# A change to a kernel

A Trainium2 kernel in Tile for eight cores. Each change is traced through the code before it is run; then its result is given, and at the end why.

## The inputs

From the reference program:

~~~python
D_MODEL = 1024
BATCH = 1
SEQ = 256
DEPTH = 2
HEAD_DIM = 64
N_GROUPS = 4
GROUP_WIDTH = D_MODEL // N_GROUPS
GROUP_HEADS = GROUP_WIDTH // HEAD_DIM
MIX_WIDTH = N_GROUPS * GROUP_WIDTH
IN_COLS = 9 * GROUP_WIDTH
MOBA_BLOCK = 256
MOBA_TOPK = 3
MOBA_QCHUNK = 16
DILATED_CFGS = ((128, 1), (512, 4), (2048, 16))
BAND = 128
CONV_WIDTH = 31
FFN_CONV_WIDTH = 3
D_FF = 2816
N_MEM = 256
ROPE_THETA = 10000.0
EPS = 1e-6
ATTN_SCALE = HEAD_DIM ** -0.5
kernel_name = 'hybrid_moba_dilated_conformer_block'
_drawn_inputs = setup_float32
def setup_float32(seed: int = 0) -> dict:
    key = jax.random.key(0)
    ks = jax.random.split(key, 24)
    f32 = jnp.float32
    def nrm(k, shape, scale):
        return jax.random.normal(k, shape, f32) * scale
    def gain(k, shape):
        return 1.0 + 0.02 * jax.random.normal(k, shape, f32)
    return {
        'x': nrm(ks[0], (BATCH, SEQ, D_MODEL), 1.0),
        'mem': nrm(ks[1], (BATCH, N_MEM, D_MODEL), 1.0),
        'norm_mix': gain(ks[2], (DEPTH, D_MODEL)),
        'w_in': nrm(ks[3], (DEPTH, D_MODEL, IN_COLS), D_MODEL ** -0.5),
        'q_norm_a': gain(ks[4], (DEPTH, HEAD_DIM)),
        'k_norm_a': gain(ks[5], (DEPTH, HEAD_DIM)),
        'q_norm_b': gain(ks[6], (DEPTH, HEAD_DIM)),
        'k_norm_b': gain(ks[7], (DEPTH, HEAD_DIM)),
        'q_norm_m': gain(ks[8], (DEPTH, HEAD_DIM)),
        'k_norm_m': gain(ks[9], (DEPTH, HEAD_DIM)),
        'mem_norm': gain(ks[10], (DEPTH, D_MODEL)),
        'w_mem_kv': nrm(ks[11], (DEPTH, D_MODEL, 2 * GROUP_WIDTH), D_MODEL ** -0.5),
        'conv_w': nrm(ks[12], (DEPTH, CONV_WIDTH, GROUP_WIDTH), CONV_WIDTH ** -0.5),
        'conv_b': nrm(ks[13], (DEPTH, GROUP_WIDTH), 0.02),
        'conv_ln_g': gain(ks[14], (DEPTH, GROUP_WIDTH)),
        'conv_ln_b': nrm(ks[15], (DEPTH, GROUP_WIDTH), 0.02),
        'w_conv_out': nrm(ks[16], (DEPTH, GROUP_WIDTH, GROUP_WIDTH), GROUP_WIDTH ** -0.5),
        'out_norm': gain(ks[17], (DEPTH, MIX_WIDTH)),
        'w_out': nrm(ks[18], (DEPTH, MIX_WIDTH, D_MODEL), MIX_WIDTH ** -0.5),
        'norm_ffn': gain(ks[19], (DEPTH, D_MODEL)),
        'w_up': nrm(ks[20], (DEPTH, D_MODEL, 2 * D_FF), D_MODEL ** -0.5),
        'ffn_conv_w': nrm(ks[21], (DEPTH, FFN_CONV_WIDTH, 2 * D_FF), FFN_CONV_WIDTH ** -0.5),
        'ffn_conv_b': nrm(ks[22], (DEPTH, 2 * D_FF), 0.02),
        'w_down': nrm(ks[23], (DEPTH, D_FF, D_MODEL), D_FF ** -0.5),
    }
def setup_float32(seed=0):
    import zlib
    import numpy as np
    out = dict(_drawn_inputs(seed))
    spreads = {}
    factors = {'q_norm_a': 7.508,
     'k_norm_a': 6.61,
     'q_norm_b': 7.186,
     'k_norm_b': 6.813,
     'q_norm_m': 5.41,
     'k_norm_m': 5.119,
     'mem_norm': 3.676,
     'conv_ln_g': 4.91,
     'conv_ln_b': 5.162,
     'out_norm': 2.747,
     'norm_ffn': 3.852,
     'ffn_conv_b': 3.697}
    for name, (base, spread) in spreads.items():
        noise = np.random.default_rng([zlib.crc32(name.encode()), seed]).standard_normal(out[name].shape)
        drawn = base * np.exp(spread * noise) if base else spread * noise
        out[name] = __import__('jax').numpy.asarray(drawn.astype(out[name].dtype))
    for name, factor in factors.items():
        out[name] = (out[name] * factor).astype(out[name].dtype)
    return out
def setup_inputs():
    return {k: jnp.asarray(v).astype(jnp.bfloat16) for k, v in setup_float32(0).items()}
~~~

## The kernel

This version passes the check below. Parts that the changes do not touch are left out, as marked.

~~~python
import numpy as np
import ml_dtypes
from concourse import mybir
import concourse.bass as bass
AF = mybir.ActivationFunctionType
ALU = mybir.AluOpType
AX = mybir.AxisListType
ET = mybir.EngineType
f32 = mybir.dt.float32
f16 = mybir.dt.float16
bf = mybir.dt.bfloat16
GROUPS = [list(range(8))]
EPS = 1e-6
NEG = -1e30
LNEXP = "natural_log_exp_and_others"
SILU = "silu_and_others"
GAINS = ("q_norm_a", "k_norm_a", "q_norm_b", "k_norm_b", "q_norm_m", "k_norm_m")
CLAMP = -43.0
DIAG = (22, 31)
def input_shard_spec():
    return {"mem": (None, ("core_a", "core_b", "hbm"), None)}
def _tables():
# ... lines 23 to 43 left out
def kernel(tc, ins, outs):
    nc = tc.nc
    V, S, P, T, D = nc.vector, nc.scalar, nc.gpsimd, nc.tensor, nc.sync
# ... lines 47 to 58 left out
    def dma(out, in_, eng=None):
        i = (eng or D).dma_start(out=out, in_=in_)
        for g in gate[0] or ():
            tc.add_manual_dep(i.ins, g.ins.name, mybir.DependencyInfo(mybir.DependencyClass.Sync, mybir.DependencyReason.DATA), reason="order")
        return i
# ... lines 64 to 66 left out
    with tc.sbuf_pool(name="sb", bufs=1) as sb, tc.psum_pool(name="pp", bufs=1) as pp, \
            tc.manual_schedule(engines={ET.PE, ET.DVE, ET.Activation, ET.Pool}):
        cnt = [0]
        def ps(bank, shape, dt=f32):
            cnt[0] += 1
            n = int(np.prod(shape[1:]))
            t = pp.tile([128, 512 if dt == f32 else 1024], dt, name=f"bank{bank}_{cnt[0]}", tag=f"bank{bank}")
            v = t[0 : shape[0], 0:n]
            if len(shape) == 3:
                v = v.rearrange("p (a b) -> p a b", a=shape[1])
            elif len(shape) == 4:
                v = v.rearrange("p (a b c) -> p a b c", a=shape[1], b=shape[2])
            return v
        def st(shape, dt, name):
            cnt[0] += 1
            return sb.tile(shape, dt, name=f"{name}_{cnt[0]}")
        def sc(shape, dt, name, bufs=1):
            cnt[0] += 1
            return sb.tile(shape, dt, name=f"{name}_{cnt[0]}", tag=name, bufs=bufs)
        def bank_group():
            first = []
            def mm(out, lhsT, rhs, stop=False):
                i = T.matmul(out, lhsT, rhs, start=not first, stop=stop, skip_group_check=True)
                first.append(i)
                return i
            return mm
        def bc_mid(ap, k):
            return ap.unsqueeze(1).to_broadcast([ap.shape[0], k, ap.shape[1]])
        def bc_in(ap, n):
            return ap.unsqueeze(2).to_broadcast([ap.shape[0], ap.shape[1], n])
        act = S.activation
# ... lines 98 to 120 left out
        def load_self(l, parts=1, engs=(None, None)):
            n = 8 // parts
            for h in range(parts):
                for j in range(4):
                    src = (selfcol, selfcol + 256, memcol + 2048, selfcol + 512)[j]
                    dma(w4[l][:, n * h : n * h + n, 64 * j : 64 * j + 64],
                        ins["w_in"][l][128 * n * h : 128 * n * (h + 1), bass.ds(src, 64)].rearrange("(k p) c -> p k c", p=128), engs[h])
        def load_kv(l, js=range(2)):
            for j in js:
                dma(wkv[l][:, :, 64 * j : 64 * j + 64],
                    ins["w_mem_kv"][l][:, bass.ds(memcol + 256 * j, 64)].rearrange("(k p) c -> p k c", p=128))
        def load_conv(l, js=range(3)):
            for j in js:
                if j == 2:
                    dma(wco[l][:], ins["w_conv_out"][l].rearrange("(k p) c -> p k c", p=128))
                    continue
                dma(wcv[l][:, 4 * j : 4 * j + 4, :],
                    ins["w_in"][l][512 * j : 512 * j + 512, 1536:2048].rearrange("(k p) c -> p k c", p=128))
        def load_out_conv(l):
            dma(woc[l][:], ins["w_out"][l][512:768, :].rearrange("(k p) c -> p k c", p=128))
        def load_out(l, part):
            w = ins["w_out"][l]
            if part < 2:
                dma(wo[l][0:64, 4 * part : 4 * part + 4, :], w[256 * part : 256 * part + 256, :].rearrange("(k p) c -> p k c", p=64))
            else:
                dma(wo[l][64:128, 0:4, :], w[768:1024, :].rearrange("(k p) c -> p k c", p=64))
        def load_up(l, j):
            dma(wup[l][:, :, 352 * j : 352 * j + 352],
                ins["w_up"][l][:, bass.ds(pid * 352 + 2816 * j, 352)].rearrange("(k p) c -> p k c", p=128))
        def load_fr():
            for gv in range(2):
                c = bass.ds(pid * 352 + 2816 * gv, 352)
                dma(fr[3 * gv : 3 * gv + 3, :, :], ins["ffn_conv_w"][:, :, c].rearrange("l j c -> j l c"))
                dma(fr[6 + gv : 7 + gv, :, :], ins["ffn_conv_b"][:, c].rearrange("(o l) c -> o l c", o=1))
        def load_down(l):
            dma(wdn[l][:, 0:2, :], ins["w_down"][l][bass.ds(pid * 352, 256), :].rearrange("(k p) c -> p k c", p=128))
            dma(wdn[l][0:96, 2, :], ins["w_down"][l][bass.ds(pid * 352 + 256, 96), :])
# ... lines 158 to 164 left out
        on = ins["out_norm"]
# ... lines 166 to 183 left out
            dma(cv[12:16, :, 64:128], on[:, 768:1024].rearrange("l (r p) -> r l p", p=64))
            dma(cv[0:8, :, :], ins["norm_ffn"].rearrange("l (r p) -> r l p", p=128))
            load_out(0, 2)
            load_conv(0, (2,))
            load_out_conv(0)
        ones = st([128, 128], bf, "ones")
        P.memset(ones[:], 2.0 ** -10)
        eps = st([128, 2], f32, "eps")
        P.memset(eps[:, 0:1], EPS)
        P.memset(eps[:, 1:2], EPS / 256)
        eps1, eps256 = eps[:, 0:1], eps[:, 1:2]
        for j, nm in enumerate(GAINS):
            dma(gr[j : j + 1, :, :], ins[nm].rearrange("(o l) d -> o l d", o=1), P)
        dma(pick[:], pick_d[bass.ds(pid // 4, 1)].rearrange("o a b c -> (o a) b c"), P)
        onesh = st([128, 128], f16, "onesh")
        P.memset(onesh[:], 1.0)
        ones18 = st([128, 128], bf, "ones18")
        P.memset(ones18[:], 2.0 ** -18)
        on256 = st([128, 128], bf, "on256")
        P.memset(on256[:], 2.0 ** -8)
        d1 = st([128, 128], bf, "d1")
        P.memset(d1[:], 0.0)
        P.memset(d1[0:64, 0:64], 2.0 ** -8)
        P.memset(d1[64:128, 64:128], 2.0 ** -8)
        NP = 4
        KP = 8 // NP
        hts = {"m": [st([128, KP, 288], f16, f"htm{h}") for h in range(NP)], "f": [st([128, KP, 256], f16, f"htf{h}") for h in range(NP)]}
        for h in range(NP):
            P.memset(hts["m"][h][:, :, 0:32], 0.0)
        msm = st([128, 9, 34], f32, "msm")
        msf = st([128, 256], f32, "msf")
        P.memset(msm[:, 0, :], 1.0)
        ub = [st([128, 258], f16, f"ub{i}") for i in range(6)]
        for i in range(6):
            P.memset(ub[i][:, 0:2], 0.0)
        snd = st([128, 8, 32], f16, "snd")
        P.memset(snd[64:128, :, :], 0.0)
        def hview(key, i):
            t = hts[key][i]
            return t[:, :, 32:288] if key == "m" else t[:]
        def hk(key, k):
            return hview(key, k // KP)[:, k % KP, :]
        def warm(bank, n):
            p = ps(bank, [128, 4, 128])
            for _ in range(n):
                T.matmul(p, ones[:], bc_mid(ones[:], 4), start=True, stop=True)
        def rstd(out, src, bias_ap, scale=1.0):
            act(out, src, AF.Ln, bias=bias_ap, scale=scale)
            act(out, out, AF.Exp, scale=-0.5)
        warm(5, 5)
        ssx = st([128, 2], f32, "ssx")
        junk = sc([128, 8, 4, 32], bf, "part10")
        junk = junk[:].rearrange("p a b c -> p (a b c)")
        junk2 = sc([128, 8, 4, 32], bf, "part11")
        junk2 = junk2[:].rearrange("p a b c -> p (a b c)")
        xmT_p = ps(6, [128, 8, 64], bf)
        xps = [ps(h, [128, 4, 256], bf) for h in range(2)]
        mhT = st([128, 8, 256], f16, "mhT")
        xT = st([128, 8, 32], f32, "xT")
        idf = st([128, 128], f32, "idf")
        mh = [st([128, 8, 32], f16, f"mh{l}") for l in range(2)]
        def gather_mem(l):
            with tc.collective(replica_groups=GROUPS, shared_outs=[mhT[:]], sems=1) as cc:
                inc = cc.remote_dma_broadcast_einops(
                    mhT[:].rearrange("p k (R f) -> p k R f", R=8), mh[l][:], remote_sem=cc.sems[0], repeat="R p k f -> S p k R f")
                cc.wait_inc(cc.sems[0], inc, acquire=[mhT[:]])
        mcol0 = st([128, 2, 2], f32, "mcol0")
        def start_own():
            p = ps(3, [128, 8, 32], bf)
            for k in range(8):
                T.transpose(p[:, k, :], xm[0:32, 128 * k : 128 * k + 128], idb[0:32, 0:32])
            S.copy(xT[:], p)
            P.tensor_copy(idf[:], idb[:])
            P.tensor_tensor(mh[1][:], mr[:], bc_in(gmem[:, 1, :], 32), ALU.mult)
        def start_ms():
            V.tensor_scalar(mcol0[:, 1, :], ssx[:], 2.0 ** -18, None, ALU.mult)
            rstd(mcol0[:, 0, :], mcol0[:, 1, :], eps256)
        def start_msb():
            p = ps(4, [128, 256])
            for t in range(2):
                ids = st([128, 128], f16, f"ids{t}")
                V.tensor_scalar(ids[:], idb[:], mcol0[:, 0, t : t + 1], None, ALU.mult)
                T.matmul(p[:, 128 * t : 128 * t + 128], onesh[:], ids[:], start=True, stop=True)
            return p
        def end_msb(p):
            S.copy(msm[:, 1:9, 0:32], p.rearrange("p (a b) -> p a b", a=8))
        tabA = [st([128, 2, 3, 64], f16, f"tabA{l}") for l in range(2)]
        tabB = [st([128, 2, 2, 64], f16, f"tabB{l}") for l in range(2)]
        Gs = st([128, 4, 2, 64], f32, "Gs")
        cvT = st([128, 2, 86], f32, "cvT")
        fT = st([128, 2, 3, 8], f32, "fT")
        def start_tabs():
            G = ps(7, [128, 4, 2, 64])
            for j in range(4):
                T.matmul(G[:, j, :, :], pick[:, j, :], gr[:], start=True, stop=True)
            def copies():
                S.copy(Gs[:], G)
                for l in range(2):
                    V.tensor_tensor(tabA[l][:, :, 2, :], bc_mid(Gs[:, 2, l, :], 2), bc_mid(Gs[:, 3, l, :], 2), ALU.mult)
            def tabs(l, G, ts=range(2)):
                eng = V if l == 0 else P
                sw = bass.AP(G.tensor, G.offset + 64 * l + 32, [list(G.ap[0]), [128, 2], [-32, 2], [1, 32]])
                for t in ts:
                    eng.tensor_tensor(tabA[l][:, t, 0:2, :], G[:, 0:2, l, :], bc_mid(csT[:, t, 0, :], 2), ALU.mult)
                    cs1 = csT[:, t, 1, :].rearrange("p (h d) -> p h d", h=2)
                    cs1 = cs1.unsqueeze(1).to_broadcast([128, 2, 2, 32])
                    eng.tensor_tensor(tabB[l][:, t, :, :].rearrange("p b (h d) -> p b h d", h=2), sw, cs1, ALU.mult)
            tabs_of.append(lambda l, ts=range(2): tabs(l, Gs[:], ts))
            copies()
        def start_cw():
            p = ps(4, [128, 2, 62], bf)
            for l in range(2):
                T.transpose(p[:, l, :], cw[:, l, :], idb[0:62, 0:62])
            V.tensor_copy(cvT[:, :, 24:86], p)
        def start_cv():
            p = ps(5, [128, 2, 24], bf)
            for l in range(2):
                T.transpose(p[:, l, :], cv[:, l, :], idb[0:24, 0:24])
            V.tensor_copy(cvT[:, :, 8:24], p[:, :, 8:24])
            V.tensor_scalar(cvT[:, :, 0:8], p[:, :, 0:8], 1.0 / 16, None, ALU.mult)
        def start_fr():
            p2 = ps(7, [128, 2, 3, 8], bf)
            for l in range(2):
                for t in range(3):
                    w = min(128, 352 - 128 * t)
                    T.transpose(p2[0:w, l, t, :], fr[:, l, 128 * t : 128 * t + w], idb[0:8, 0:8])
            V.tensor_copy(fT[:, :, 0:2, :], p2[:, :, 0:2, :])
            return V.tensor_copy(fT[0:96, :, 2, :], p2[0:96, :, 2, :])
        dgc = [st([128, 2 * n, 128], f16, f"dgc{l}") for l, n in enumerate(DIAG)]
        def conv_diag(l, a, b, eng):
            eng.tensor_tensor(dgc[l][:, a:b, :], bc_mid(idb[:], b - a), bc_in(cvT[:, l, 24 + a : 24 + b], 128), ALU.mult)
        made = [0, 0]
        def diags(l, n):
            for _ in range(n):
                a, b = made[l], min(made[l] + 4, 2 * DIAG[l])
                if a < b:
                    conv_diag(l, a, b, P)
                made[l] = b
        def diags_v(l, n):
            for _ in range(n):
                a, b = made[l], min(made[l] + 4, 2 * DIAG[l])
                for j in range(a, b):
                    V.tensor_scalar(dgc[l][:, j, :], idb[:], cvT[:, l, 24 + j : 25 + j], None, ALU.mult)
                made[l] = b
        for t in range(2):
            for k in range(8):
# ... lines 330 to 336 left out
        V.tensor_scalar(gmix[:], gp0[:, :, 0:8], 1.0 / 16, None, ALU.mult)
        gmem = st([128, 2, 8], f32, "gmem")
        V.tensor_copy(gmem[:], gp0[:, :, 8:16])
        for k in range(8):
            T.transpose(xmT_p[:, k, 32:64], xm[32:64, 128 * k : 128 * k + 128], idb[32:64, 32:64])
        sq0 = st([128, 8, 32], bf, "sq0")
        def x_out(k):
            V.tensor_scalar(hk("m", 2 * k), xps[0][:, k, :], gmix[:, 0, 2 * k : 2 * k + 1], None, ALU.mult)
            act(hk("m", 2 * k + 1), xps[1][:, k, :], AF.Copy, scale=gmix[:, 0, 2 * k + 1 : 2 * k + 2])
# ... lines 346 to 348 left out
        V.tensor_tensor(sq0[:], raw[:], raw[:], ALU.mult)
        warm(5, 2)
        mp0 = ps(5, [128, 32])
        for k in range(8):
            T.matmul(mp0, ones[:], sq0[:, k, :], start=(k == 0), stop=(k == 7))
        warm(3, 3)
        rm = st([128, 32], f32, "rm")
        mr = sc([128, 8, 32], f32, "rog")
        x_out(1)
        rstd(rm[:], mp0, eps1)
        x_out(2)
        x_out(3)
        start_cw()
        V.tensor_tensor(mr[:], raw[:], bc_mid(rm[:], 8), ALU.mult)
        gate[0] = [V.tensor_tensor(mh[0][:], mr[:], bc_in(gmem[:, 0, :], 32), ALU.mult)]
        diags(0, 1)
        gather_mem(0)
        later_loads()
# ... lines 367 to 370 left out
        C_FFN, C_ON, C_ONC, C_CB, C_LG, C_LB, C_CW = 0, 8, 16, 18, 20, 22, 24
        kmT = [st([64, 256], f16, f"kmT{l}") for l in range(2)]
        vmm = [None, None]
        def mem_steps(l, b0, b1):
            o = {}
            def proj_k():
                o["kt"] = ps(b0, [64, 2, 256])
                for k in range(8):
                    T.matmul(o["kt"][:, 0, :], wkv[l][:, k, 0:64], mhT[:, k, :], start=(k == 0), stop=(k == 7))
            def proj_v():
                o["vp"] = ps(b1, [128, 2, 64])
                for t in range(2):
                    for k in range(8):
                        T.matmul(o["vp"][:, t, :], mhT[:, k, 128 * t : 128 * t + 128], wkv[l][:, k, 64:128], start=(k == 0), stop=(k == 7))
            def stats():
                sq = sc([64, 256], bf, "ksq")
                act(sq[:], o["kt"][:, 0, :], AF.Square)
                T.matmul(o["kt"][:, 1, :], ones[0:64, 0:64], sq[:], start=True, stop=True)
                o["rs"] = sc([64, 256], f32, "krs")
                rstd(o["rs"][:], o["kt"][:, 1, :], eps1[0:64], 16.0)
            def copied():
                vmm[l] = sc([128, 2, 64], f16, "vm")
                S.copy(vmm[l][:], o["vp"])
            def scaled():
                V.tensor_tensor(kmT[l][:], o["kt"][:, 0, :], o["rs"][:], ALU.mult)
            return proj_k, proj_v, stats, copied, scaled
        def mix(l, x, extra=()):
# ... lines 398 to 400 left out
            def a_proj0():
                o["pq"] = [ps(2 + t, [128, 256]) for t in range(2)]
                for k in range(6):
                    for t in range(2):
                        T.matmul(o["pq"][t], hk("m", k)[:, 128 * t : 128 * t + 128], w4[l][:, k, :], start=(k == 0), stop=False)
            def a_proj1():
                for t in range(2):
                    for k in range(6, 8):
                        T.matmul(o["pq"][t], hk("m", k)[:, 128 * t : 128 * t + 128], w4[l][:, k, :], start=False, stop=(k == 7))
# ... lines 410 to 421 left out
            def a_ev(t):
                qf = o["qf", t] = sc([128, 4, 64], f16, f"qf{t}")
                S.copy(qf[:].rearrange("p a b -> p (a b)"), o["pq"][t])
                sq = o["sq", t] = sc([128, 3, 64], f32, f"asq{t}")
                act(sq[:], qf[:, 0:3, :], AF.Square)
            def a_rope(t):
                qf = o["qf", t]
                t1 = o["t1", t] = sc([128, 3, 64], f16, f"t1{t}")
                V.tensor_tensor(t1[:], qf[:, 0:3, :], tabA[l][:, t, :, :], ALU.mult)
                t2 = o["t2", t] = sc([128, 2, 64], f16, f"t2{t}")
                pa = qf[:, 0:2, :]
                swapped = bass.AP(pa.tensor, pa.offset + 32, [list(pa.ap[0]), [64, 2], [-32, 2], [1, 32]])
                V.tensor_tensor(t2[:].rearrange("p b (h d) -> p b h d", h=2), swapped,
                                tabB[l][:, t, :, :].rearrange("p b (h d) -> p b h d", h=2), ALU.mult)
            def a_red(t):
                ss = o["ss", t] = sc([128, 3], f32, f"ass{t}")
                V.tensor_reduce(ss[:], o["sq", t][:], AX.X, ALU.add)
                rstd(ss[:], ss[:], o["e"][:, t : t + 1], 1.0 / 64)
                V.tensor_tensor(o["t1", t][:, 0:2, :], o["t1", t][:, 0:2, :], o["t2", t][:], ALU.add)
            def a_qn(t):
                qn = o["qn", t] = sc([128, 3, 64], f16, f"qn{t}")
                V.tensor_tensor(qn[:], o["t1", t][:], bc_in(o["ss", t][:], 64), ALU.mult)
                o["tp", t] = ps(t, [64, 2, 128], f16)
                for j in range(2):
                    T.transpose(o["tp", t][:, j, :], qn[:, j, :], idh)
                if t == 0:
                    o["tm"] = ps(7, [64, 2, 128], f16)
                T.transpose(o["tm"][:, t, :], qn[:, 2, :], idh)
            def a_v():
                v = o["v"] = sc([128, 2, 64], f16, "v")
                for t in range(2):
                    if l == 0:
                        act(v[:, t, :], o["qf", t][:, 3, :], AF.Copy, scale=o["rv"][:, t : t + 1])
                    else:
                        P.tensor_scalar(v[:, t, :], o["qf", t][:, 3, :], o["rv"][:, t : t + 1], None, ALU.mult)
            def a_qkT(t):
                if t == 0:
                    o["qkT"] = sc([64, 2, 2, 128], f16, "qkT")
                    V.tensor_copy(o["qkT"][:, 0, :, :], o["tp", t])
                else:
                    V.tensor_copy(o["qkT"][:, 1, :, :], o["tp", t])
                    o["qmT"] = sc([64, 1, 128], f16, "qmT")
                    S.copy(o["qmT"][:], o["tm"][:, bass.ds(pid // 4, 1), :])
            def a_s0():
                for n, s in (("lg", [128, 384]), ("nm", [128, 3]), ("sm", [128, 3]), ("ars", [128, 3])):
                    o[n] = sc(s, f32, n)
                o["pr"] = sc([128, 640], f16, "pr")
                o["pT"] = sc([128, 5, 128], f16, "pT")
                o["lp", 0] = ps(2, [128, 128])
                T.matmul(o["lp", 0], o["qkT"][:, 0, 0, :], o["qkT"][:, 0, 1, :], start=True, stop=True)
            def a_s1():
                o["lp", 1] = ps(3, [128, 256])
                T.matmul(o["lp", 1].rearrange("p (a b) -> p a b", a=2), o["qkT"][:, 1, 0, :], o["qkT"][:, :, 1, :], start=True, stop=True)
            def a_s2():
                o["lp", 2] = ps(6, [128, 256])
                T.matmul(o["lp", 2], o["qmT"][:, 0, :], kmT[l][:], start=True, stop=True)
            RNG = ((0, 128), (128, 384), (384, 640))
            def a_max(i):
                a, b = RNG[i]
                lp = o["lp", i]
                if i < 2:
                    V.tensor_tensor_reduce(out=o["lg"][:, a:b], in0=lp, in1=bias[:, a:b], scale=-1.0, scalar=1e38,
                                           op0=ALU.add, op1=ALU.min, accum_out=o["nm"][:, i : i + 1])
                    act(o["pr"][:, a:b], o["lg"][:, a:b], AF.Exp, bias=o["nm"][:, i : i + 1], scale=-1.0, accum_out=o["sm"][:, i : i + 1])
                else:
                    V.tensor_reduce(o["nm"][:, 2:3], lp, AX.X, ALU.max, negate=True)
                    act(o["pr"][:, a:b], lp, AF.Exp, bias=o["nm"][:, 2:3], accum_out=o["sm"][:, 2:3])
            def a_pn(i):
                a, b = RNG[i]
                V.reciprocal(o["ars"][:, i : i + 1], o["sm"][:, i : i + 1])
                V.tensor_scalar(o["pr"][:, a:b], o["pr"][:, a:b], o["ars"][:, i : i + 1], None, ALU.mult)
                n = (b - a) // 128
                o["pt", i] = ps((0, 1, 7)[i], [128, n, 128], f16)
                for j in range(n):
                    T.transpose(o["pt", i][:, j, :], o["pr"][:, a + 128 * j : a + 128 * j + 128], idh)
            def a_pT(i):
                a, b = (0, 1, 3)[i], (1, 3, 5)[i]
                if i == 1:
                    V.tensor_copy(o["pT"][:, a:b, :], o["pt", i])
                else:
                    S.copy(o["pT"][:, a:b, :], o["pt", i])
            def a_pv(i):
                v, pT = o["v"], o["pT"]
                if i == 0:
                    o["po"] = ps(2, [64, 256])
                    T.matmul(o["po"][:, 0:128], v[:, 0, :], pT[:, 0, :], start=True, stop=True)
                elif i == 1:
                    T.matmul(o["po"][:, 128:256], v[:, 0, :], pT[:, 1, :], start=True, stop=False)
                    T.matmul(o["po"][:, 128:256], v[:, 1, :], pT[:, 2, :], start=False, stop=True)
                    gate[0] = [V.tensor_copy(snd[0:64, :, :].rearrange("p a b -> p (a b)"), o["po"])]
                else:
                    pm = ps(6, [128, 128])
                    for j in range(2):
                        T.matmul(pm[64:128, :], vmm[l][:, j, :], pT[:, 3 + j, :], start=(j == 0), stop=(j == 1), tile_position=(0, 64))
                    gate[0].append(S.copy(snd[64:128, bass.ds((pid // 4) * 4, 4), :], pm[64:128, :].rearrange("p (a b) -> p a b", a=4)))
            def a_send():
                rcv = o["rcv"] = sc([128, 8, 32], f16, "rcv")
                with tc.collective(replica_groups=GROUPS, shared_outs=[rcv[:]], sems=1) as cc:
                    inc = cc.remote_dma_broadcast_einops(rcv[:], snd[:], remote_sem=cc.sems[0], rearrange="R p S f -> S p R f")
                    cc.wait_inc(cc.sems[0], inc, acquire=[rcv[:]])
            def c_win(i):
                if i == 0:
                    o["win"] = sc([128, 8, 64], f16, "win")
                    o["rw"] = sc([128, 64], f16, "rw")
                    (V if l == 0 else P).tensor_copy(o["rw"][:].rearrange("p (a b) -> p a b", a=2), msm[:, bass.ds(pid, 2), 0:32])
                for q in range(i * NP // 2, (i + 1) * NP // 2):
                    (V if l == 0 or q >= 2 else P).tensor_tensor(o["win"][:, KP * q : KP * q + KP, :], hts["m"][q][:, :, bass.ds(pid * 32, 64)], bc_mid(o["rw"][:], KP), ALU.mult)
            def c_proj(i):
                if i == 0:
                    o["cp"] = ps(4, [128, 4, 64])
                    o["cmm"] = bank_group()
                for k in range(4 * i, 4 * i + 4):
                    for c in range(4):
                        o["cmm"](o["cp"][:, c, :], wcv[l][:, k, 128 * c : 128 * c + 128], o["win"][:, k, :], stop=(k == 7))
            def c_gate():
                g = o["g"] = sc([128, 2, 64], f32, "cg")
                V.tensor_scalar(g[:], o["cp"][:, 2:4, :], CLAMP, None, ALU.max)
            def sigmoid(g):
                act(g, g, AF.Exp, scale=-1.0)
                act(g, g, AF.Ln, bias=1.0)
                act(g, g, AF.Exp, scale=-1.0)
            def c_sig(i):
                g = o["g"][:]
                if i == 0:
                    act(g, g, AF.Exp, scale=-1.0)
                elif i == 1:
                    act(g, g, AF.Ln, bias=1.0)
                else:
                    act(g, g, AF.Exp, scale=-1.0)
            def c_u():
                u = o["u"] = sc([128, 2, 64], f16, "cu")
                V.tensor_tensor(u[:], o["cp"][:, 0:2, :], o["g"][:], ALU.mult)
                o["cz"] = ps(5, [128, 512])
                o["czmm"] = bank_group()
            def c_prod():
                j0, j1 = DIAG[l], 31
                o["prod"] = sc([128, 2 * (j1 - j0), 32], f16, "prod")
                ua = o["u"][:]
# ... lines 560 to 565 left out
                )
            def c_diag(j0, j1):
                for j in range(j0, j1):
                    for t in range(2):
                        o["czmm"](z(32 * t, 1), dgc[l][:, 2 * j + t, :], o["u"][:, t, 2 + j : 34 + j], stop=(j == 30))
            def c_sum():
                for j in range(31 - DIAG[l]):
                    o["czmm"](o["cz"][:, 0:64], idh, o["prod"][:, 2 * j : 2 * j + 2, :], stop=(j == 30 - DIAG[l]))
            def z(a, n):
                r = o["cz"][:, a : a + 32 * n]
                return r.rearrange("p (t r) -> p t r", t=n) if n > 1 else r
            def c_y0():
                y = sc([128, 2, 32], f16, "cy")
                V.tensor_tensor(y[:], z(0, 2), bc_in(cvT[:, l, C_CB : C_CB + 2], 32), ALU.add)
                for a in range(2):
                    for b in range(2):
                        T.matmul(z(64, 2)[:, a, :], cen1 if a == b else cen0, y[:, b, :], start=(b == 0), stop=(b == 1))
            def c_y1():
                ysq = sc([128, 2, 32], bf, "cysq")
                act(ysq[:], z(64, 2), AF.Square)
                yg = o["yg"] = sc([128, 2, 32], f32, "cyg")
                V.tensor_tensor(yg[:], z(64, 2), bc_in(cvT[:, l, C_LG : C_LG + 2], 32), ALU.mult)
                vp = ps(0, [128, 32])
                for t in range(2):
                    T.matmul(vp, on256[:], ysq[:, t, :], start=(t == 0), stop=(t == 1))
                o["cr"] = sc([128, 32], f32, "crs")
                rstd(o["cr"][:], vp, eps1)
            def c_ln():
                y = o["y2"] = sc([128, 2, 32], f32, "cy2")
                V.tensor_tensor(y[:], o["yg"][:], bc_mid(o["cr"][:], 2), ALU.mult)
                V.tensor_tensor(y[:], y[:], bc_in(cvT[:, l, C_LB : C_LB + 2], 32), ALU.add)
                e = o["e2"] = sc([128, 2, 32], f32, "ce2")
                V.tensor_scalar(e[:], y[:], CLAMP, None, ALU.max)
                sigmoid(e[:])
            def c_out():
                s = sc([128, 2, 32], f16, "cs")
                V.tensor_tensor(s[:], o["y2"][:], o["e2"][:], ALU.mult)
                for c in range(2):
                    for k in range(2):
                        T.matmul(z(160, 2)[:, c, :], wco[l][:, k, 128 * c : 128 * c + 128], s[:, k, :], start=(k == 0), stop=(k == 1))
            def c_cog():
                og = o["cog"] = sc([128, 2, 32], f16, "cog")
                V.tensor_tensor(og[:], z(160, 2), bc_in(cvT[:, l, C_ONC : C_ONC + 2], 32), ALU.mult)
                osq = o["cosq"] = sc([128, 2, 32], bf, "cosq")
                act(osq[:], z(160, 2), AF.Square)
            def c_gp():
                gp = ps(1, [128, 32])
                for t in range(2):
                    T.matmul(gp, on256[:], o["cosq"][:, t, :], start=(t == 0), stop=(t == 1))
                o["cr2"] = sc([128, 32], f32, "crs2")
                rstd(o["cr2"][:], gp, eps1)
            def c_mm():
                cn = sc([128, 2, 32], f16, "cn")
                V.tensor_tensor(cn[:], o["cog"][:], bc_mid(o["cr2"][:], 2), ALU.mult)
                for h in range(2):
                    for c in range(2):
                        for d in range(4):
                            e = 4 * h + d
                            o["wmm"][h](o["wp"][h][:, d, :], woc[l][:, c, 128 * e : 128 * e + 128], cn[:, c, :], stop=(c == 1))
            def p_sq():
                rcv = o["rcv"]
                dyn = bass.ds((pid // 4) * 4, 4)
                sq = sc([128, 8, 32], bf, "rsq")
                V.tensor_tensor(sq[0:64, :, :], rcv[0:64, :, :], rcv[0:64, :, :], ALU.mult)
                V.tensor_tensor(sq[64:128, 0:4, :], rcv[64:128, dyn, :], rcv[64:128, dyn, :], ALU.mult)
                gp = ps(7, [128, 2, 32])
                for r in range(4, 8):
                    T.matmul(gp[:, 1, :], d1[0:64, :], sq[0:64, r, :], start=(r == 4), stop=(r == 7))
                for r in range(4):
                    T.matmul(gp[:, 0, :], d1[:], sq[:, r, :], start=(r == 0), stop=(r == 3))
                og = o["og"] = sc([128, 8, 32], f32, "rog")
                P.tensor_tensor(og[0:64, :, :], rcv[0:64, :, :], bc_in(cvT[0:64, l, C_ON : C_ON + 8], 32), ALU.mult)
                P.tensor_tensor(og[64:128, 0:4, :], rcv[64:128, dyn, :], bc_in(cvT[64:128, l, C_ON : C_ON + 4], 32), ALU.mult)
                o["rs"] = sc([128, 2, 32], f32, "ors")
                rstd(o["rs"][:], gp, eps1)
            def p_mx():
                rs, og = o["rs"], o["og"]
                mx = o["mx"] = sc([128, 8, 32], f16, "mx")
                V.tensor_tensor(mx[:, 0:4, :], og[:, 0:4, :], bc_mid(rs[:, 0, :], 4), ALU.mult)
                V.tensor_tensor(mx[0:64, 4:8, :], og[0:64, 4:8, :], bc_mid(rs[0:64, 1, :], 4), ALU.mult)
            def p_mm():
                o["wp"] = [ps(b, [128, 4, 32]) for b in (3, 4)]
                o["wmm"] = [bank_group() for _ in range(2)]
            def p_half(h):
                    mx = o["mx"]
                    for r in (4, 5, 6, 7, 0, 1, 2, 3):
                        n = 128 if r < 4 else 64
                        for d in range(4):
                            e = 4 * h + d
                            o["wmm"][h](o["wp"][h][:, d, :], wo[l][0:n, r, 128 * e : 128 * e + 128], mx[0:n, r, :])
            both = [
                (0.0, a_proj0), (0.73, a_proj1), (1.35, lambda: a_ev(0)), (1.4, a_ms),
                (1.8, lambda: a_ev(1)), (1.9, lambda: a_rope(0)), (2.2, lambda: a_red(0)),
                (2.4, lambda: a_rope(1)), (2.45, lambda: a_red(1)), (2.5, lambda: a_qn(0)), (2.61, lambda: a_qkT(0)), (2.62, a_s0),
                (2.7, lambda: a_qn(1)), (2.8, lambda: a_max(0)), (2.9, lambda: a_qkT(1)), (3.8, a_s1),
            ]
            early = [
                (1.38, lambda: warm(5, 3)), (2.82, lambda: c_win(0)), (2.83, lambda: c_win(1)),
                (3.95, lambda: c_proj(0)), (4.0, lambda: a_max(1)), (4.01, a_v),
                (4.02, lambda: a_pn(0)), (4.075, a_s2), (4.08, lambda: c_proj(1)), (4.1, lambda: a_pn(1)), (4.12, lambda: a_pT(0)),
                (4.2, lambda: a_max(2)), (4.3, c_gate), (4.31, lambda: c_sig(0)), (4.32, lambda: c_sig(1)),
                (4.4, lambda: a_pT(1)), (4.41, lambda: a_pv(0)), (4.42, lambda: c_sig(2)), (4.5, lambda: a_pn(2)), (4.56, c_u),
                (4.6, lambda: a_pv(1)), (4.61, lambda: c_diag(0, 10)), (4.7, lambda: a_pT(2)),
                (4.75, lambda: a_pv(2)), (4.8, a_send),
                (4.86, lambda: c_diag(10, 17)), (4.861, c_prod),
                (4.9, lambda: c_diag(17, DIAG[0])), (4.95, c_sum), (5.0, c_y0), (5.1, c_y1), (5.4, c_ln), (5.5, p_sq), (5.75, c_out), (5.8, c_cog), (5.85, p_mx), (7.05, c_gp), (7.1, p_mm), (7.2, lambda: p_half(0)), (7.3, lambda: p_half(1)), (7.5, c_mm),
            ]
            late = [
                (1.45, lambda: c_win(0)), (1.46, lambda: c_win(1)), (1.5, lambda: c_proj(0)), (1.7, lambda: c_proj(1)), (1.95, a_v),
                (2.55, c_gate), (2.56, lambda: c_sig(0)), (2.57, lambda: c_sig(1)), (2.58, lambda: c_sig(2)),
                (3.2, c_u), (3.85, a_s2), (3.9, lambda: a_pn(0)), (3.92, lambda: c_diag(0, 10)), (3.95, lambda: a_pT(0)), (4.0, lambda: a_max(1)), (4.1, lambda: a_max(2)),
                (4.2, lambda: c_diag(10, 20)), (4.4, lambda: a_pn(1)), (4.42, lambda: a_pv(0)), (4.43, lambda: c_diag(20, 31)),
                (4.5, lambda: a_pn(2)), (4.51, c_y0), (4.55, lambda: a_pT(1)), (4.6, lambda: a_pT(2)), (4.7, lambda: a_pv(1)), (4.8, lambda: a_pv(2)),
                (4.85, a_send), (4.9, c_y1), (5.0, c_ln), (6.0, p_sq),
                (6.5, c_out), (6.6, c_cog), (6.61, p_mx), (6.65, c_gp), (6.8, p_mm), (6.9, lambda: p_half(0)), (7.0, lambda: p_half(1)), (7.3, c_mm),
            ]
            for t, f in both + (early if l == 0 else late):
                add(t, f)
            for _, _, f in sorted(steps, key=lambda s: (s[0], s[1])):
                f()
            return o["wp"], x
        def all_gather(key, h, mo):
            ms = msm if key == "m" else msf
            dst = [hview(key, i).rearrange("p k (R f) -> p k R f", R=8) for i in range(NP)]
            outs_ = [t[:] for t in hts[key]] + [ms[:]]
            with tc.collective(replica_groups=GROUPS, shared_outs=outs_, sems=NP + 1) as cc:
                inc = []
                for i in range(NP):
                    inc.append(cc.remote_dma_broadcast_einops(dst[i], h[i][:], remote_sem=cc.sems[i], repeat="R p k f -> S p k R f"))
                if key == "m":
                    inc.append(cc.remote_dma_broadcast_einops(msm[:, 1:9, :], mo[:], remote_sem=cc.sems[NP], repeat="R p f -> S p R f"))
                else:
                    dm = msf[:].rearrange("p (R f) -> p R f", R=8)
                    inc.append(cc.remote_dma_broadcast_einops(dm, mo[:, 0:32], remote_sem=cc.sems[NP], repeat="R p f -> S p R f"))
                for i in range(NP + 1):
                    cc.wait_inc(cc.sems[i], inc[i], acquire=[outs_[i]])
        def residual(x, delta, g, key):
            xn = sc([128, 8, 32], f32, "xn", 2)
            sq = sc([128, 8, 32], bf, "nsq")
            h = [sc([128, KP, 32], f16, "h", 2 * NP) for _ in range(NP)]
            for i in range(2):
                a = slice(4 * i, 4 * i + 4)
                V.tensor_tensor(xn[:, a, :], x[:, a, :], delta[i], ALU.add)
                for q in range(i * NP // 2, (i + 1) * NP // 2):
                    b = slice(KP * q, KP * q + KP)
                    V.tensor_tensor(h[q][:], xn[:, b, :], bc_in(g[:, b], 32), ALU.mult)
            act(sq[:], xn[:], AF.Square)
            warm(5, 3)
            p = ps(6, [128, 32])
            for k in range(8):
                T.matmul(p, ones18[:], sq[:, k, :], start=(k == 0), stop=(k == 7))
            mo = sc([128, 34], f32, "mo", 2)
            act(mo[:, 0:32], p, AF.Ln, bias=eps256)
            gate[0] = [act(mo[:, 0:32], mo[:, 0:32], AF.Exp, scale=-0.5)]
            if key == "m":
                jk = sc([128, 2, 32], f32, "jk")
                for a, src in ((1, p), (0, mo[:, 0:32])):
                    gate[0].append(V.tensor_tensor_reduce(out=jk[:, a, :], in0=src, in1=own32, scale=1.0, scalar=0.0,
                                                          op0=ALU.mult, op1=ALU.add, accum_out=mo[:, 32 + a : 33 + a]))
            all_gather(key, h, mo)
            warm(5, 1)
            return xn[:]
        def prep_diag(l, t):
            w = min(128, 352 - 128 * t)
            src = fT[0:w, l, t, 0:6].unsqueeze(2).to_broadcast([w, 6, w])
            P.tensor_tensor(dg[l][0:w, :, 0:w], bc_mid(idb[0:w, 0:w], 6), src, ALU.mult)
            src = fT[:, l, 1, 3:6].unsqueeze(2).to_broadcast([128, 3, 128])
            P.tensor_tensor(dv[l][:], bc_mid(idb[:], 3), src, ALU.mult)
        def ffn(l, in_wait):
            W = [min(128, 352 - 128 * t) for t in range(3)]
            ups, cps, hs = {}, {}, {}
            def up(i, q):
                t, gv = divmod(i, 2)
                w = W[t]
                if q == 0:
                    ups[i] = ps(i % 4, [128, 256])
                c0 = 352 * gv + 128 * t
                for k in range(KP * q, KP * q + KP):
                    T.matmul(ups[i][0:w, :], wup[l][:, k, c0 : c0 + w], hk("f", k), start=(k == 0), stop=(k == 7))
            def evac(i):
                w = W[i // 2]
                V.tensor_tensor(ub[i][0:w, 2:258], ups[i][0:w, :], msf[0:w, :], ALU.mult)
            def conv(i):
                t, gv = divmod(i, 2)
                w = W[t]
                cps[i] = ps({3: 2, 4: 3, 5: 0}[i], [128, 256])
                for j in range(3):
                    m = dv[l][:, j, :] if i == 3 else dg[l][0:w, 3 * gv + j, 0:w]
                    T.matmul(cps[i][0:w, :], m, ub[i][0:w, j : j + 256], start=(j == 0), stop=(j == 2))
                if gv == 0:
                    hs["a", t] = sc([128, 256], f16, f"fa{t}")
                    act(hs["a", t][0:w, :], cps[i][0:w, :], AF.Silu, bias=fT[0:w, l, t, 6:7])
            def gate_val(t):
                    i, w = 2 * t + 1, W[t]
                    hs[t] = sc([128, 256], bf, f"fh{t}")
                    V.scalar_tensor_tensor(hs[t][0:w, :], cps[i][0:w, :], fT[0:w, l, t, 7:8], hs["a", t][0:w, :], ALU.add, ALU.mult)
# ... lines 762 to 775 left out
            def glu(t):
                hs[t] = sc([128, 256], bf, f"fh{t}")
                V.tensor_tensor(hs[t][0 : W[t], :], hs["y", 2 * t + 1][0 : W[t], :], hs["a", t][0 : W[t], :], ALU.mult)
# ... lines 779 to 787 left out
            def whole(i):
                for q in range(NP):
                    up(i, q)
# ... lines 791 to 801 left out
            whole(5)
            tap(2, 1)
            evac(5)
            tap(2, 2)
            acc = [ps(4 + b, [128, 2, 256]) for b in range(4)]
            mms = [bank_group() for _ in range(4)]
            def down(t, b):
                w = W[t]
                for kk in range(2):
                    d0 = 128 * (2 * b + kk)
                    mms[b](acc[b][:, kk, :], wdn[l][0:w, t, d0 : d0 + 128], hs[t][0:w, :], stop=(t == 2))
            conv(3)
            conv(4)
            conv(5)
            S.preload_act_table_set(LNEXP)
            gate_val(1)
            gate_val(2)
            n = 2 if l == 1 else 4
            part = [sc([128, 8, 8 // n, 32], bf, f"part{l}{i}") for i in range(n)]
            rcv = [sc([128, 8, 8 // n, 32], bf, f"prc{l}{i}") for i in range(n)]
            for b in range(4):
                down(0, b)
            for h in range(2):
                for t in (1, 2):
                    for b in (2 * h, 2 * h + 1):
                        down(t, b)
                for b in (2 * h, 2 * h + 1):
                    if l == 1:
                        dst = part[h][:, :, slice(b % 2, b % 2 + 3, 2), :]
                    else:
                        dst = part[b][:]
                    dst = dst.rearrange("p s k r -> p k s r")
                    src = acc[b].rearrange("p k (s r) -> p k s r", s=8)
                    if b % 2 == 0:
                        V.tensor_copy(dst, src)
                    else:
                        gate[0] = [S.copy(dst, src)]
            with tc.collective(replica_groups=GROUPS, shared_outs=[t[:] for t in rcv], sems=n) as cc:
                inc = []
                for i in range(n):
                    inc.append(cc.remote_dma_broadcast_einops(rcv[i][:], part[i][:], remote_sem=cc.sems[i], rearrange="R p S k f -> S p R k f"))
                for i in range(n):
                    cc.wait_inc(cc.sems[i], inc[i], acquire=[rcv[i][:]])
            in_wait()
            return rcv
        def summed(rcv):
            out = []
            for i in range(2):
                p = ps(i, [128, 4, 32])
                mm = bank_group()
                for b in range(2):
                    for r in range(8):
                        mm(p[:, 2 * b : 2 * b + 2, :], idb[:], rcv[2 * i + b][:, r, :, :], stop=(r == 7))
                out.append(p)
            return out
        msb = []
        mk, mv, mt, mc, ms_ = mem_steps(0, 6, 5)
        dg = [None, None]
        dv = [None, None]
        def diag(l):
            dg[l] = st([128, 6, 128], bf, f"dg{l}")
            dv[l] = st([128, 3, 128], bf, f"dv{l}")
            prep_diag(l, 2)
        extra = [
            (0.55, 22, lambda: diags(0, 12)),
            (1.95, 0, lambda: msb.append(start_msb())),
            (2.56, 2, lambda: end_msb(msb[0])),
            (2.55, 4, mk),
            (3.78, 5, mv),
            (3.79, 6, mt),
            (3.9, 7, mc),
            (4.05, 8, ms_),
            (4.43, 9, start_cv),
            (4.86, 10, lambda: load_up(0, 0)),
            (4.87, 11, lambda: load_up(0, 1)),
            (5.2, 12, start_own),
            (4.865, 12, lambda: tabs_of[0](1)),
            (4.88, 18, lambda: load_down(0)),
            (4.865, 19, load_fr),
            (4.87, 13, lambda: diags(1, 2)),
            (7.8, 15, lambda: diags(1, 4)),
        ]
        wp, x = mix(0, xT[:], extra)
        x = residual(x, wp, cvT[:, 0, C_FFN : C_FFN + 8], "f")
        gate[0] = [start_fr()]
        gather_mem(1)
        load_self(1)
        diag(0)
        diags(1, 14 - made[1] // 4)
        load_kv(1)
        load_conv(1, (0,))
        mk, mv, mt, mc, ms_ = mem_steps(1, 2, 6)
        def mem_in_wait():
            mk()
            mt()
            mv()
            ms_()
            mc()
        rcv = ffn(0, mem_in_wait)
        load_conv(1, (1, 2))
        x = residual(x, summed(rcv), gmix[:, 1, :], "m")
        load_out_conv(1)
        diags_v(1, 2)
        load_out(1, 0)
        load_out(1, 1)
        load_out(1, 2)
        load_up(1, 0)
        wp, x = mix(1, x, [(5.2, 3, lambda: diag(1)), (4.86, 0, lambda: load_up(1, 1)), (4.87, 1, lambda: load_down(1))])
        x = residual(x, wp, cvT[:, 1, C_FFN : C_FFN + 8], "f")
        xr = st([128, 2, 128], f32, "xr")
        def turn_x():
            for i in range(2):
                p = ps(2 + i, [128, 2, 128])
                for b in range(2):
                    for q in range(2):
                        c = 64 * i + 32 * q
                        T.matmul(p[c : c + 32, b, :], x[:, 4 * i + 2 * q + b, :], idf[:], start=True, stop=True, tile_position=(0, c))
                V.tensor_copy(xr[64 * i : 64 * i + 64, :, :], p[64 * i : 64 * i + 64, :, :])
        rcv = ffn(1, turn_x)
        full = [xs[64 * i : 64 * i + 64, :, :].rearrange("p a (b c) -> p (a b) c", c=256) for i in range(2)]
        xo = st([128, 2, 128], bf, "xo")
        for i in range(2):
            p = ps(i, [128, 2, 128])
            h = slice(64 * i, 64 * i + 64)
            for r in range(8):
                for b in range(2):
                    T.matmul(p[h, b, :], rcv[i][:, r, 2 * b : 2 * b + 2, :], idb[:], start=(r == 0 and b == 0), stop=(r == 7),
                             skip_group_check=True, tile_position=(0, 64 * i))
            V.tensor_tensor(xo[h, :, :], p[h, :, :], xr[h, :, :], ALU.add)
        with tc.collective(replica_groups=GROUPS, shared_outs=full, sems=2) as cc:
            inc = []
            for i in range(2):
                inc.append(cc.remote_dma_broadcast_einops(full[i], xo[64 * i : 64 * i + 64, :, :].rearrange("p a b -> p (a b)"), remote_sem=cc.sems[i], repeat="R p f -> S p R f"))
            for i in range(2):
                cc.wait_inc(cc.sems[i], inc[i], acquire=[full[i]])
        o = outs[0][0].rearrange("(R r) (q c) -> q r R c", r=32, q=4)
        for q in range(4):
            (D if q % 2 == 0 else S).dma_start(out=o[q], in_=full[q // 2][32 * (q % 2) : 32 * (q % 2) + 32, :, :])
~~~

## The check

Each version is built for the chip and then run in the instruction-level simulator with its race detector on. The run must end, and the outputs must be finite and agree with the reference within bounds. A version can fail by a data race, a semaphore race, a deadlock, NaN or inf, wrong values, a read of memory that it has not written, or a refusal by the build. The simulator fills memory that was never written with NaN and refuses most reads of bytes that still belong to an earlier tile. Tile gives a tile its slot at its first write; tiles of one tag take their slots in the order in which the code first writes them, while other ready work may be reordered; a deadlock over slots is found when the kernel is built.

## Change 1, to the kernel above

~~~diff
--- before.py
+++ after.py
@@ -253,8 +253,9 @@
             for k in range(8):
                 T.transpose(p[:, k, :], xm[0:32, 128 * k : 128 * k + 128], idb[0:32, 0:32])
             S.copy(xT[:], p)
+        def start_mh1():
+            P.tensor_tensor(mh[1][:], mr[:], bc_in(gmem[:, 1, :], 32), ALU.mult)
             P.tensor_copy(idf[:], idb[:])
-            P.tensor_tensor(mh[1][:], mr[:], bc_in(gmem[:, 1, :], 32), ALU.mult)
         def start_ms():
             V.tensor_scalar(mcol0[:, 1, :], ssx[:], 2.0 ** -18, None, ALU.mult)
             rstd(mcol0[:, 0, :], mcol0[:, 1, :], eps256)
@@ -636,8 +637,10 @@
                 og = o["og"] = sc([128, 8, 32], f32, "rog")
                 P.tensor_tensor(og[0:64, :, :], rcv[0:64, :, :], bc_in(cvT[0:64, l, C_ON : C_ON + 8], 32), ALU.mult)
                 P.tensor_tensor(og[64:128, 0:4, :], rcv[64:128, dyn, :], bc_in(cvT[64:128, l, C_ON : C_ON + 4], 32), ALU.mult)
+                o["gp"] = gp
+            def p_rs():
                 o["rs"] = sc([128, 2, 32], f32, "ors")
-                rstd(o["rs"][:], gp, eps1)
+                rstd(o["rs"][:], o["gp"], eps1)
             def p_mx():
                 rs, og = o["rs"], o["og"]
                 mx = o["mx"] = sc([128, 8, 32], f16, "mx")
@@ -660,15 +663,14 @@
                 (2.7, lambda: a_qn(1)), (2.8, lambda: a_max(0)), (2.9, lambda: a_qkT(1)), (3.8, a_s1),
             ]
             early = [
-                (1.38, lambda: warm(5, 3)), (2.82, lambda: c_win(0)), (2.83, lambda: c_win(1)),
-                (3.95, lambda: c_proj(0)), (4.0, lambda: a_max(1)), (4.01, a_v),
-                (4.02, lambda: a_pn(0)), (4.075, a_s2), (4.08, lambda: c_proj(1)), (4.1, lambda: a_pn(1)), (4.12, lambda: a_pT(0)),
-                (4.2, lambda: a_max(2)), (4.3, c_gate), (4.31, lambda: c_sig(0)), (4.32, lambda: c_sig(1)),
-                (4.4, lambda: a_pT(1)), (4.41, lambda: a_pv(0)), (4.42, lambda: c_sig(2)), (4.5, lambda: a_pn(2)), (4.56, c_u),
-                (4.6, lambda: a_pv(1)), (4.61, lambda: c_diag(0, 10)), (4.7, lambda: a_pT(2)),
+                (1.38, lambda: warm(5, 3)), (2.57, a_v), (2.82, lambda: c_win(0)), (2.83, lambda: c_win(1)),
+                (3.95, lambda: c_proj(0)), (3.96, lambda: c_proj(1)), (4.0, lambda: a_max(1)),
+                (4.02, lambda: a_pn(0)), (4.06, c_gate), (4.07, lambda: c_sig(0)), (4.075, a_s2), (4.076, lambda: warm(2, 2)), (4.1, lambda: a_pn(1)), (4.12, lambda: a_pT(0)),
+                (4.15, lambda: c_sig(1)), (4.2, lambda: a_max(2)), (4.25, lambda: c_sig(2)),
+                (4.4, lambda: a_pT(1)), (4.41, lambda: a_pv(0)), (4.45, c_u), (4.46, lambda: c_diag(0, 10)), (4.5, lambda: a_pn(2)),
+                (4.55, c_prod), (4.6, lambda: a_pv(1)), (4.61, lambda: c_diag(10, 17)), (4.7, lambda: a_pT(2)),
                 (4.75, lambda: a_pv(2)), (4.8, a_send),
-                (4.86, lambda: c_diag(10, 17)), (4.861, c_prod),
-                (4.9, lambda: c_diag(17, DIAG[0])), (4.95, c_sum), (5.0, c_y0), (5.1, c_y1), (5.4, c_ln), (5.5, p_sq), (5.75, c_out), (5.8, c_cog), (5.85, p_mx), (7.05, c_gp), (7.1, p_mm), (7.2, lambda: p_half(0)), (7.3, lambda: p_half(1)), (7.5, c_mm),
+                (4.9, lambda: c_diag(17, DIAG[0])), (4.95, c_sum), (5.0, c_y0), (5.05, p_sq), (5.1, c_y1), (5.15, p_rs), (5.4, c_ln), (5.5, p_mx), (5.6, lambda: warm(1, 3)), (5.75, c_out), (5.8, c_cog), (7.05, c_gp), (7.1, p_mm), (7.2, lambda: p_half(0)), (7.3, lambda: p_half(1)), (7.5, c_mm),
             ]
             late = [
                 (1.45, lambda: c_win(0)), (1.46, lambda: c_win(1)), (1.5, lambda: c_proj(0)), (1.7, lambda: c_proj(1)), (1.95, a_v),
@@ -676,7 +678,7 @@
                 (3.2, c_u), (3.85, a_s2), (3.9, lambda: a_pn(0)), (3.92, lambda: c_diag(0, 10)), (3.95, lambda: a_pT(0)), (4.0, lambda: a_max(1)), (4.1, lambda: a_max(2)),
                 (4.2, lambda: c_diag(10, 20)), (4.4, lambda: a_pn(1)), (4.42, lambda: a_pv(0)), (4.43, lambda: c_diag(20, 31)),
                 (4.5, lambda: a_pn(2)), (4.51, c_y0), (4.55, lambda: a_pT(1)), (4.6, lambda: a_pT(2)), (4.7, lambda: a_pv(1)), (4.8, lambda: a_pv(2)),
-                (4.85, a_send), (4.9, c_y1), (5.0, c_ln), (6.0, p_sq),
+                (4.85, a_send), (4.9, c_y1), (5.0, c_ln), (6.0, p_sq), (6.1, p_rs),
                 (6.5, c_out), (6.6, c_cog), (6.61, p_mx), (6.65, c_gp), (6.8, p_mm), (6.9, lambda: p_half(0)), (7.0, lambda: p_half(1)), (7.3, c_mm),
             ]
             for t, f in both + (early if l == 0 else late):
@@ -871,14 +873,15 @@
             (3.79, 6, mt),
             (3.9, 7, mc),
             (4.05, 8, ms_),
-            (4.43, 9, start_cv),
+            (4.44, 9, start_cv),
             (4.86, 10, lambda: load_up(0, 0)),
             (4.87, 11, lambda: load_up(0, 1)),
+            (4.3, 12, start_mh1),
             (5.2, 12, start_own),
             (4.865, 12, lambda: tabs_of[0](1)),
             (4.88, 18, lambda: load_down(0)),
             (4.865, 19, load_fr),
-            (4.87, 13, lambda: diags(1, 2)),
+            (5.06, 13, lambda: diags(1, 2)),
             (7.8, 15, lambda: diags(1, 4)),
         ]
         wp, x = mix(0, xT[:], extra)
~~~

### Trace

1. The diff, hunk by hunk.
 - `start_own` loses its two Pool instructions. The new `start_mh1` holds them in swapped order: `mh[1]` from `mr` (tag `rog`) and `gmem`, then `idf` from `idb`.
 - `p_sq` stores `o["gp"]` (bank 7). The new `p_rs` allocates `ors` and runs `rstd` on it.
 - `early`: `a_v` moves 4.01 to 2.57, `c_proj(1)` 4.08 to 3.96, `c_gate` to 4.06, and the `c_sig` steps to 4.07, 4.15 and 4.25. `c_u` goes to 4.45, the first two `c_diag` steps to 4.46 and 4.61, and `c_prod` to 4.55. `p_sq` goes to 5.05 and `p_mx` to 5.5, with `p_rs` at 5.15. New: `warm(2, 2)` at 4.076 and `warm(1, 3)` at 5.6.
 - `late`: `p_rs` at 6.1.
 - `extra`: `start_cv` to 4.44, `start_mh1` at 4.3, `diags(1, 2)` from 4.87 to 5.06.

2. Tag `rog` has one slot. Its tiles are `mr`, then `og` of layer 0, then `og` of layer 1. `p_sq` now writes `og` at 5.05, while `start_own` stays at 5.2. Would `mr` be read after its slot went to `og`? The last printed reader is `P.tensor_tensor(mh[1][:], mr[:], ...)`, and `start_mh1` runs it at 4.3. It precedes `og` on Pool, and Tile sees the read. Its inputs `mr` and `gmem` are written before `mix` is called. `mh[1]` is first sent by `gather_mem(1)`, after `mix(0, ...)` returns. `idf` moves earlier only, and its source `idb` already feeds transposes before `mix`. The order is kept because the read moved ahead of the reuse.

3. `start_own` still fills `xT` at 5.2 through bank 3. The previous bank 3 tile is `o["lp", 1]`, from 3.8, read by `a_max(1)` at 4.0. The next is `wp[0]` in `p_mm` at 7.1. `residual` reads `xT` after `mix`. Nothing lies in between.

4. Bank 7: `tm` is written from 2.5 and last read at 2.9. `pt` 2 is allocated at 4.5 and read by `a_pT(2)` at 4.7. `gp` follows at 5.05 and is read by `p_rs` at 5.15. Could another bank 7 tile be written between `p_sq` and `p_rs`? The steps between are `diags(1, 2)` at 5.06, without PSUM, and `c_y1` at 5.1, which uses bank 0 for `vp` and the `cz` bank. None is there. In `late`, nothing stands between 6.0 and 6.1. `c_gp` uses a local `gp`, so no printed line rebinds the key. `p_mx` at 5.5 (6.61 in `late`) finds `o["rs"]` set.

5. Bank 2 and `warm(2, 2)`: `lp` 0 is written at 2.62. `a_max(0)` at 2.8 reads it on VectorE, and its `act` reads `lg`, not PSUM. The warm tile is [128, 4, 128] fp32, 512 columns, exactly one bank. Does it overwrite something live? `po` is first written at 4.41 by `a_pv(0)`, after the warm matmuls on the same TensorE queue. The only wait is on the VectorE read of 2.8, which sits earlier in VectorE order and depends on nothing at 4.076. No live data is lost and no cycle forms.

6. Bank 1 and `warm(1, 3)`: `pt` 1 is written at 4.1 and copied out by `a_pT(1)` at 4.4 on VectorE. The warm tile is at 5.6, and `c_gp` takes the bank at 7.05. The operand `ones` is set long before. Both warms use `start=True`, which by the Trainium skill's PSUM page clears bits only in the bank written, so groups open in banks 3, 4, 5 or 7 are untouched.

7. Bank 5: `vp` of `mv` (3.78) is read by `mc` at 3.9. `start_cv` at 4.44 writes bank 5, and two VectorE instructions read it. `c_u` at 4.45 creates `cz`, first written at 4.46 by `c_diag(0, 10)`. Had `start_cv` come after `c_diag(0, 10)`, its tile would compete with `cz`, but 4.44 sorts before 4.46. The first `cz` matmul waits for the VectorE reads, which precede `c_u`'s VectorE multiply. `cvT[:, :, 8:24]` is then ready for `c_y0` at 5.0 and for `og` at 5.05.

8. The `cz` group: the first trip is j=0, t=0 with `start=not first` true, columns 0 to 31. j=0, t=1 writes columns 32 to 63 with the bits cleared, so it overwrites. The middle piece is j=10 to 16 at 4.61, the last 17 to 21 at 4.9, and `c_sum` adds j 0 to 8 of `prod` (31 minus 22 is 9). `u` has 64 columns and the slice ends at 34+21=55. `dgc[0]` has 44 slots, and `diags(0, 1)` plus `diags(0, 12)` give 13 blocks of 4, capped at 44, by 0.55. `c_prod` at 4.55 follows `c_u` and precedes `c_sum`; part of its body is left out. The printed reads are served.

9. The gate chain: `c_proj(0)` at 3.95 and `c_proj(1)` at 3.96 read `win`, all four quarters of which are written at 2.82 and 2.83. The `wcv` loads are issued before `mix`, as far as printed. `cp` in bank 4 follows `start_msb`'s tile, read at 2.56. `c_gate` at 4.06 follows k=7. The three `c_sig` steps run Exp, Ln, Exp in order at 4.07, 4.15 and 4.25, ahead of `c_u` at 4.45. Bank 4 is next written at 7.1.

10. `a_v` at 2.57 reads `qf` of both t (1.35 and 1.8) and `o["rv"]`. Is `rv` set by then? The printed lines do not show its write; `a_ms` at 1.4 in `both` is left out. Layer 1 runs the same function at 1.95 from the same list, consistent with `rv` existing after 1.4. `v` is then read at 4.41 and 4.6, later than its write.

11. `a_s2` at 4.075 still follows `ms_` at 4.05, which reads bank 6 and writes `kmT[0]`. `a_pn(0)`, `a_pT(0)` and `a_max(2)` keep their mutual order: 4.02, 4.12, 4.2.

12. Deadlock through the exchange: at 5.05 TensorE, VectorE and Pool meet work that needs `rcv`, now ahead of `c_y1`. Could some core's send depend on work behind this point? `snd` is written at 4.6 and 4.75 from `po` and `pm`, and `a_send` is at 4.8. Their inputs are all earlier than 4.8, so each core can send before waiting. Pool's `diags(1, 2)` at 5.06 stands behind `og`, but `dgc[1]` is first used in layer 1. The count stays 2+4 blocks, then `14 - 24 // 4` = 8 more, covering 56 and then up to 62 in `diags_v`.

13. Weighing: no new tag or SBUF tile appears, and the moved Pool operands are SBUF. The riskiest new access is `og` taking `mr`'s slot at 5.05, and `(4.3, 12, start_mh1)` closes it. Next is `cz` in bank 5, closed by `start_cv` at 4.44. What remains is the unseen part of `a_ms` and `c_prod`. The forecast is a pass.

Verdict before the run: it passes the check (chance of passing: 93 in 100).

### Result

The version passed the check.

## Why change 1 passed

A near version deadlocked:

~~~text
concourse.bass_interp.DeadlockException: Deadlock detected!
Tile rog_141_657 (needed by I-658, InstTensorTensor from kernel.py::637) is waiting for a slot of tag 'rog' of pool 'sb' (bufs=1); all of that tag's slots are held by rog_79_288.
If the tiles on a line above must be live at the same time, raise bufs= for their tag or give some of them another tag.
Core 0, ins I-659, InstTensorTensor from kernel.py::638 deadlocked waiting for instruction I-658, InstTensorTensor from kernel.py::637 to start in instruction I-659
Core 0, ins I-660, InstTensorTensor from kernel.py::314 deadlocked waiting for instruction I-659, InstTensorTensor from kernel.py::638 to start in instruction I-660
[cut]
~~~

From that version to this one:

~~~diff
--- before.py
+++ after.py
@@ -254,6 +254,7 @@
                 T.transpose(p[:, k, :], xm[0:32, 128 * k : 128 * k + 128], idb[0:32, 0:32])
             S.copy(xT[:], p)
+        def start_mh1():
+            P.tensor_tensor(mh[1][:], mr[:], bc_in(gmem[:, 1, :], 32), ALU.mult)
             P.tensor_copy(idf[:], idb[:])
-            P.tensor_tensor(mh[1][:], mr[:], bc_in(gmem[:, 1, :], 32), ALU.mult)
         def start_ms():
             V.tensor_scalar(mcol0[:, 1, :], ssx[:], 2.0 ** -18, None, ALU.mult)
@@ -876,4 +877,5 @@
             (4.86, 10, lambda: load_up(0, 0)),
             (4.87, 11, lambda: load_up(0, 1)),
+            (4.3, 12, start_mh1),
             (5.2, 12, start_own),
             (4.865, 12, lambda: tabs_of[0](1)),
~~~

The tightest place is tag `rog`, which `sc` gives one slot. `mr` takes it first; `og = o["og"] = sc([128, 8, 32], f32, "rog")` needs it next. The last printed reader of `mr` is `P.tensor_tensor(mh[1][:], mr[:], bc_in(gmem[:, 1, :], 32), ALU.mult)`, on Pool.

Pool is listed in `tc.manual_schedule(engines=...)`, and the message's chain shows Pool instructions starting one behind another. Change 1 moves `p_sq` to 5.05, and `start_own` stays at 5.2. The near version left the `mr` read inside `start_own`. So the first write of `og` waited for a slot whose release needed a read behind it on the same queue. The message says this: `rog_141_657` waits for a slot held by `rog_79_288` (`og` of layer 0 and `mr`: by the hunk headers line 637 is the first write of `og`, and `mr` is the only printed `rog` tile before it), with bufs=1, and I-659 and I-660 wait behind I-658.

The passing version moves the read into `start_mh1` and adds `(4.3, 12, start_mh1)`, ahead of 5.05, so `mr` is released first. In the kernel before the change `p_sq` stood at 5.5, after `start_own` at 5.2, which protected the same two lines.

The rule that decides the case, a one-slot tag released only after the last access of its tile (here the read of `mr`), fits the message, which shows the slot still held.

On a chip. No chip run of this version is shown, and a pass in the simulator leaves that open.

The trace in hindsight. The forecast was right. Step 2 decided it, with the right line, though it asked only whether `mr` would be read after reuse; the near run shows that order ends in a deadlock.

Step 9 is false: "Bank 4 is next written at 7.1". `p_mm` at 7.1 only allocates; bank 4 is first written by `p_half(1)` at 7.3. Step 8 is false: "give 13 blocks of 4"; the 13 trips build 11 blocks, since 44 / 4 = 11. Step 10 is false in "from the same list": layer 1 takes `a_v` from `late`, layer 0 from `early`; only `a_ms` stands in `both`. None of these affects the outcome.

Step 9 on the `wcv` loads, step 8 on `c_prod` and step 10 on `o["rv"]` rested on left-out lines. The pass settles these for the simulator.

To carry over. When a step that first writes a new tile of a bufs=1 tag is moved earlier on an engine in manual order, check that every read of the tag's previous tile, above all one on that same engine, still comes before it.
